# A change to a kernel

A Trainium2 kernel in raw Bass. Each change is traced through the code before it is run; then its result is given, and at the end why.

## The inputs

From the reference program:

~~~python
D_MODEL = 1024
BATCH = 1
SEQ = 256
DEPTH = 1
EPS = 1e-5
HYENA_WIDTH = D_MODEL // 2
SHORT_CONV = 3
FILTER_EMB_DIM = 17
FILTER_BANDS = (FILTER_EMB_DIM - 1) // 2
FILTER_HIDDEN = 64
DECAY_TARGET = 1e-2
FAST_DECAY_PCT = 0.3
SLOW_DECAY_PCT = 1.5
ATTN_HEADS = 4
ATTN_HEAD_DIM = 64
ATTN_V_DIM = 2 * ATTN_HEAD_DIM
ATTN_WIDTH = ATTN_HEADS * ATTN_V_DIM
Q_BLOCK = 128
N_BRANCHES = 2
IN_COLS = 3 * HYENA_WIDTH + 3 * ATTN_WIDTH + N_BRANCHES * D_MODEL
N_EXPERTS = 32
TOP_K = 4
D_EXPERT = D_MODEL
SWIGLU_LIMIT = 7.0
SWIGLU_ALPHA = 1.702
EXPERT_BLOCK = 256
kernel_name = "hybrid_hyena_diffattn_moe_adaln"
~~~

The reference program's inputs, by name, type and shape:

~~~text
x: float32 [1, 256, 1024]
c: float32 [1, 1024]
w_ada: float32 [1, 1024, 6144]
b_ada: float32 [1, 6144]
norm_mix_g: float32 [1, 1024]
w_in: float32 [1, 1024, 5120]
b_in: float32 [1, 5120]
hy_conv_w: float32 [1, 3, 1536]
hy_conv_b: float32 [1, 1536]
filt_w1: float32 [1, 17, 64]
filt_b1: float32 [1, 64]
filt_w2: float32 [1, 64, 64]
filt_b2: float32 [1, 64]
filt_w3: float32 [1, 64, 64]
filt_b3: float32 [1, 64]
filt_w4: float32 [1, 64, 1024]
filt_freq: float32 [1, 64]
hy_d_skip: float32 [1, 512]
lambda_qk: float32 [1, 4, 64]
attn_subln_g: float32 [1, 128]
w_hy_out: float32 [1, 512, 1024]
w_attn_out: float32 [1, 512, 1024]
w_mix_out: float32 [1, 1024, 1024]
norm_ffn_g: float32 [1, 1024]
w_router: float32 [1, 1024, 32]
b_router: float32 [1, 32]
w_gate_up: float32 [1, 32, 1024, 2048]
b_gate_up: float32 [1, 32, 2048]
w_down: float32 [1, 32, 1024, 1024]
b_down: float32 [1, 32, 1024]
final_norm_g: float32 [1024]
~~~

## The kernel

This version passes the check below. Parts that the changes do not touch are left out, as marked.

~~~python
import math
from contextlib import ExitStack
import concourse.bass as bass
from concourse import mybir
F32 = mybir.dt.float32
I32 = mybir.dt.int32
ALU = mybir.AluOpType
ACT = mybir.ActivationFunctionType
AX = mybir.AxisListType
P = 128
D = 1024
L = 256
TT = L // P
KD = D // P
# ... lines 15 to 17 left out
E = 32
# ... lines 19 to 21 left out
ITEMS = 48
EXTRA = ITEMS - E
# ... lines 24 to 29 left out
for _name, _w in (("ident", P), ("tri", P), ("iota", P), ("ones", P), ("lane", 1), ("lane32", 1), ("erev", E), ("odd", 8), ("quad", E),
                  ("item", ITEMS), ("dist", TT * L)):
# ... lines 32 to 34 left out
def host_tables():
# ... lines 36 to 64 left out
    put("item", np.arange(ITEMS)[None, :])
# ... lines 66 to 70 left out
def build(nc, a, out):
    with ExitStack() as ctx:
# ... lines 73 to 86 left out
        table_i = ctx.enter_context(nc.sbuf_tensor("table_i", [1, 64], I32))
        ps = ctx.enter_context(nc.psum_tensor("ps", [P, 8, 512], F32))
# ... lines 89 to 102 left out
        NJ, NC = 4, 2
        y = b_down = span("prm", 0, D)
# ... lines 105 to 165 left out
        ef = tiny(ITEMS)
        ohI = tiny(ITEMS + 2)
# ... lines 168 to 175 left out
        hTp = at("ht", 0, 1024).rearrange("p (k s) -> p k s", k=KD)
# ... lines 177 to 192 left out
        def sem(name):
            return ctx.enter_context(nc.semaphore(name))
        names = """tab_in x_in prm_in filt_in decay_in dft_in inv_in ada_in lam_in bv_in br_in wr_in gain_in
# ... lines 196 to 204 left out
            consumed tr_done sc_done ga_done pt_done
            g_rdy sig_rdy act_rdy actT_rdy y_rdy ga_sb pt_sb sel_rdy wt_rdy mask_rdy
            sc_tile fin_sq fin_rdy dve_step act_step dve_loop pool_step""".split()
        S = {n: sem(n) for n in names}
        s_front = [sem(f"front_in{j}") for j in range(6)]
        s_slot = [sem(f"slot_in{k}") for k in range(10)]
        s_last = [sem(f"last_down_in{c}") for c in range(4)]
# ... lines 212 to 227 left out
        blocks = [("ada", 0, j) for j in range(4)]
        for j in range(6):
            blocks.append(("in", j, 0))
            if j in ada_after:
                g, pair = ada_after[j]
                blocks += [("ada", g, 2 * pair), ("ada", g, 2 * pair + 1)]
        blocks += [("in", j, 0) for j in range(6, 10)] + [("hy", 0, 0), ("att", 0, 0), ("mix", 0, 0), ("mix", 1, 0)]
        where = {b: n for n, b in enumerate(blocks)}
        def block_source(b):
            kind, i, j = b
            if kind == "ada":
                return w_ada[0, 256 * j:256 * (j + 1), 2048 * i:2048 * (i + 1)].rearrange("(k p) n -> p k n", p=P)
            if kind == "in":
                return w_in[0, :, 512 * i:512 * (i + 1)].rearrange("(k p) n -> p k n", p=P)
            if kind == "hy":
                return a["w_hy_out"][0].rearrange("(k p) n -> p k n", p=P)
            if kind == "att":
                return a["w_attn_out"][0].rearrange("(k p) n -> p k n", p=P)
            return a["w_mix_out"][0, 512 * i:512 * (i + 1), :].rearrange("(k p) n -> p k n", p=P)
        def block_view(b):
            kind = b[0]
            k = {"ada": 2, "in": 8, "hy": 4, "att": 4, "mix": 4}[kind]
            return ring[where[b] % 6].rearrange("p (k n) -> p k n", k=k)
        w_gu, w_dn = a["w_gate_up"], a["w_down"]
        in8, in9, hy, att, mix0, mix1 = (ring[where[b] % 6] for b in blocks[-6:])
# ... lines 253 to 278 stand in the diff
            def wait_used(b):
                kind, i, j = b
                if kind == "ada":
                    sp.wait_ge(S["ada_used"], 4 * i + j + 1)
                elif kind == "in":
                    sp.wait_ge(S["u_ps"], 2 * i + 2)
                elif kind == "mix":
                    sp.wait_ge(S["mix_ps"], i + 3)
                else:
                    sp.wait_ge(S["pj_ps"], KD)
            sp.dma_start(at("tab"), a["t_small"]).then_inc(S["tab_in"], 16)
            sp.wait_ge(S["prm_zero"], 1)
            rows = lambda v: v.rearrange("(r n) -> r n", n=P)
            pieces = [(C_C, 8, rows(a["c"][0])), (C_BHY, 20, rows(a["b_in"][0, 0:2560])),
                      (C_BG, 16, rows(a["b_in"][0, 3072:5120])),
                      (C_W, 36, a["hy_conv_w"][0].rearrange("j (r n) -> (j r) n", n=P)), (C_CB, 12, rows(a["hy_conv_b"][0])),
                      (C_DS, 4, rows(a["hy_d_skip"][0])), (C_SG, 1, a["attn_subln_g"])]
            for r0, n, src in pieces:
                sp.dma_start(prm[r0:r0 + n, :], src).then_inc(S["prm_in"], 16)
            for r, name in ((C_F, "filt_b1"), (C_F + 1, "filt_b2"), (C_F + 2, "filt_b3"), (C_F + 3, "filt_freq")):
                sp.dma_start(prm[r:r + 1, 0:64], a[name]).then_inc(S["prm_in"], 16)
            for n, b in enumerate(blocks):
                if n >= 6:
                    wait_used(blocks[n - 6])
                sp.dma_start(block_view(b), block_source(b)).then_inc(s_front[n % 6], 16)
                if n == 0:
                    sp.dma_start(decay, a["t_decay"].rearrange("s (t p) c -> p s t c", p=P)).then_inc(S["decay_in"], 16)
                elif n == 2:
                    sp.dma_start(dft, a["t_dft"].rearrange("(t p) f -> p t f", p=P)).then_inc(S["dft_in"], 16)
            def gate_up(place_, expert, j):
                dst, landed, _ = place_
                src = w_gu[expert, j] if isinstance(expert, int) else w_gu[bass.ds(expert, 1), j]\
                    .rearrange("o p n -> p (o n)")
                sp.dma_start(dst, src).then_inc(landed, 16)
            def down(place_, expert, c):
                dst, landed, _ = place_
                src = w_dn[expert, c] if isinstance(expert, int) else w_dn[bass.ds(expert, 1), c]\
                    .rearrange("o p n -> p (o n)")
                sp.dma_start(dst, src).then_inc(landed, 16)
            wait_used(blocks[-6])
            gate_up(place(0, 0), 0, 0)
            sp.wait_ge(S["s_ps"], 2 * HEADS)
            gate_up(place(0, 1), 0, 1)
            wait_used(blocks[-5])
# ... lines 323 to 369 stand in the diff
                    sp.wait_ge(S["fin_rdy"], 2 * t + h + 1)
                    sp.dma_start(out[0, t * P:(t + 1) * P, 512 * h:512 * (h + 1)], fin[:, t, 512 * h:512 * (h + 1)])\
                        .then_inc(S["out_done"], 16)
            sp.wait_ge(S["out_done"], 16 * TT * 2)
        @block.gpsimd
        def _(pool):
            nc.gpsimd.memset(prm, 0.0).then_inc(S["prm_zero"], 1)
            pool.wait_ge(S["filt_sb"], TT)
            nc.gpsimd.memset(at("qm"), 0.0).then_inc(S["qm_zero"], 1)
            pool.wait_ge(S["kB_ps"], 2)
            nc.gpsimd.memset(uraw[:, :, 0:1], 0.0).then_inc(S["pad_zero"], 1)
            nc.gpsimd.memset(uraw[:, :, 257:258], 0.0).then_inc(S["pad_zero"], 1)
            pool.wait_ge(S["bc_sb"], 6)
            for t in range(TT):
                pool.wait_ge(S["xs_rdy"], t + 1)
                nc.gpsimd.tensor_tensor(xn[:, t, :], xn[:, t, :], gsB, ALU.mult).then_inc(S["pool_step"], 1)
                pool.wait_ge(S["pool_step"], t + 1)
                nc.gpsimd.tensor_tensor(xn[:, t, :], xn[:, t, :], shB, ALU.add).then_inc(S["h2_rdy"], 1)
        @block.tensor
        def _(pe):
            mm = pe.matmul
            def bank(b, n=512, o=0):
                return ps[:, b, o:o + n]
            def front_in(b):
# ... lines 394 to 462 left out
            def unit(n):
                blk, half = n // 2, n % 2
# ... lines 465 to 472 left out
                if blk == 5:
                    for k in range(KD):
                        last = mm(bank(b), hT[:, k, half * P:(half + 1) * P], w[:, k, :],
                                  start=(k == 0), stop=(k == KD - 1))
                else:
                    for c in range(2):
                        cc = 2 * half + c
# ... lines 480 to 616 left out
            def residual_turned(b, t, half):
                for kk in range(4):
                    k = 4 * half + kk
# ... lines 620 to 650 left out
                for h in range(2):
                    last = mm(bank(2 * t + h), ident, x[:, t, h * 512:(h + 1) * 512],
                              start=True, stop=False, skip_group_check=True)
            last.then_inc(S["res_ps"], 1)
            pe.wait_ge(S["m_rdy"], 1)
            mm(bank(5, 32, 128), tri, M[:, 0, :], start=True, stop=True)
            mm(bank(5, 32, 160), ones, M[:, 0, :], start=True, stop=False)
            mm(bank(5, 32, 160), tri, M[:, 1, :], start=False, stop=True).then_inc(S["rank_ps"], 1)
            mm(bank(4, 32, 0), ones, M[:, 0, :], start=True, stop=False)
            mm(bank(4, 32, 0), ones, M[:, 1, :], start=False, stop=True)
            for t in range(TT):
                last = mm(ps[0:32, 4, 128:256], M[:, t, :], ones, start=(t == 0), stop=(t == TT - 1))
            last.then_inc(S["cnt_ps"], 1)
            def gather(p):
                pe.wait_ge(S["sel_rdy"], p + 1)
                for half in range(2):
                    b = 7 - half
                    for kk in range(4):
                        k = 4 * half + kk
                        for t in range(TT):
                            last = mm(bank(b, 128, kk * 128), xn[:, t, k * P:(k + 1) * P], Sel[:, t, :],
                                      start=(t == 0), stop=(t == TT - 1))
                    last.then_inc(S["ga_done"], 1)
            def gate_up(p, s):
                for h in range(2):
# ... lines 676 to 682 stand in the diff
                    for kk in range(2):
                        k = 2 * j + kk
                        for b in range(2):
                            for h in range(2):
                                o = kk * 2048 + b * 1024 + h * 512
                                last = mm(ps[64 * h:64 * h + 64, 4 + b, :], hTp[:, k, s * 64:(s + 1) * 64],
                                          w[:, o:o + 512], start=False, stop=(k == KD - 1))
                    last.then_inc(S["consumed"], 1)
            def act_transpose():
                for j in range(4):
                    last = pe.transpose(bank(7, 128, j * 128), act_o[:, j * P:(j + 1) * P], ident)
                last.then_inc(S["tr_done"], 1)
            def down(pieces):
                n = KD // len(pieces)
                for c, (rows, landed, count) in enumerate(pieces):
                    pe.wait_ge(landed, count)
                    for qq in range(n):
                        q = n * c + qq
                        lhs = actT[:, q % 4, (q // 4) * 64:(q // 4) * 64 + 64]
                        for h in range(2):
                            last = mm(ps[64 * h:64 * h + 64, 6, :], lhs,
                                      rows[:, qq * D + h * 512:qq * D + (h + 1) * 512],
                                      start=(q == 0), stop=(q == 7))
                    if q % 4 == 3:
                        last.then_inc(S["consumed"], 1)
            def scatter(stop):
                for t in range(TT):
                    for h in range(2):
                        last = mm(bank(2 * t + h), Pw[:, t, :], y[:, h * 512:(h + 1) * 512],
                                  start=False, stop=stop, skip_group_check=True)
                    if stop and t < TT - 1:
                        last.then_inc(S["sc_tile"], 1)
                last.then_inc(S["sc_done"], 1)
            def place_weights():
                for t in range(TT):
                    last = pe.transpose(bank(7, 128, t * 128), Wt[:, t, :], ident)
                last.then_inc(S["pt_done"], 1)
            pe.wait_ge(S["gub_in"], 32)
            pe.wait_ge(S["h2_rdy"], TT)
            gather(0)
            pe.wait_ge(S["cnt_sb"], 2)
            mm(bank(5, 48, 384), cntT2[0:E, :], tri[0:E, 0:48], start=True, stop=True).then_inc(S["ex_ps"], 1)
            pe.wait_ge(S["mask_rdy"], 1)
            pe.wait_ge(S["ga_sb"], 2)
            gate_up(0, 0)
            pe.wait_ge(S["g_all"], TOPK)
            for t in range(TT):
                last = pe.transpose(ps[0:32, 6, 128 * t:128 + 128 * t], G[:, t, :], ident)
            last.then_inc(S["gt_ps"], 1)
            pe.wait_ge(S["gt_sb"], 1)
            pe.wait_ge(S["bd_sb"], 1)
            for t in range(TT):
# ... lines 735 to 780 stand in the diff
        @block.scalar
        def _(act):
            A = nc.scalar.activation
            step = Steps(act, S["act_step"])
            for dst, name in ((zT[0:17, :], a["t_z"]), (w1[0:17, :], a["filt_w1"][0]), (w2[0:64, :], a["filt_w2"][0]),
                              (w3[0:64, :], a["filt_w3"][0]), (w4[0:64, :], a["filt_w4"][0])):
                act.dma_start(dst, name).then_inc(S["filt_in"], 16)
            act.dma_start(x, a["x"][0].rearrange("(t p) d -> p t d", p=P)).then_inc(S["x_in"], 16)
            for q in range(4):
                act.dma_start(adr[0][32 * q:32 * q + 32, :], a["b_ada"][0, 512 * q:512 * (q + 1)].partition_broadcast(32))\
                    .then_inc(S["gain_in"], 16)
            for r0, name in ((0, "norm_ffn_g"), (64, "norm_mix_g")):
                for h in range(2):
                    act.dma_start(gain[r0 + 32 * h:r0 + 32 * h + 32, :],
                                  a[name][0, 512 * h:512 * (h + 1)].partition_broadcast(32)).then_inc(S["gain_in"], 16)
            act.dma_start(at("lam"), a["lambda_qk"][0].rearrange("a b -> (a b)").partition_broadcast(P))\
                .then_inc(S["lam_in"], 16)
            def bias_rows(g):
                for q in range(4):
                    o = g * 2048 + q * 512
                    act.dma_start(adr[g][32 * q:32 * q + 32, :], a["b_ada"][0, o:o + 512].partition_broadcast(32))\
                        .then_inc(S["ada_in"], 16)
            act.wait_ge(S["prmT_sb"], 1)
            sig(act, A(at("cs", 0, 8), prmT[:, C_C:C_C + 8], ACT.Sigmoid), "sig_c", 1)
            def sine(n):
                act.wait_ge(S[f"ang_{n}"], 1)
                A(hid[0:64, :], ang[0:64, :], ACT.Sin).then_inc(S[f"hid_{n}"], 1)
# ... lines 808 to 810 left out
            for t in range(TT):
                A(xn[:, t, :], x[:, t, :], ACT.Square, accum_out=ss[:, t:t + 1]).then_inc(S["x_sq"], 1)
# ... lines 813 to 815 left out
            for b in range(2):
                act.dma_start(sel_bias[E * b:E * b + E, :], a["b_gate_up"][0, :, D * b:D * (b + 1)]).then_inc(S["gub_in"], 16)
# ... lines 818 to 820 left out
            sig(act, A(lam2, lam2, ACT.Exp), "lam_e", 1)
            act.dma_start(wr, a["w_router"][0].rearrange("(k p) e -> p k e", p=P)).then_inc(S["wr_in"], 16)
            act.wait_ge(S["kA_ps"], 1)
            step(A(kA[:, 0, :], ps[:, 6, :], ACT.Copy))
            step(A(kN, ps[:, 6, :], ACT.Copy))
            sig(act, A(kA[:, 1, :], ps[:, 7, :], ACT.Copy), "kA_sb", 1)
            act.wait_ge(S["mc_sb"], 1)
            act.wait_ge(S["xT_ps"], 1)
            for k in range(KD // 2, KD):
                last = A(hT[:, k, :], ps[:, k // 2, (k % 2) * 256:(k % 2) * 256 + 256], ACT.Identity,
                         scale=modc[:, 0, 2 + k // 4, k % 4:k % 4 + 1], bias=modc[:, 0, k // 4, k % 4:k % 4 + 1])
            last.then_inc(S["h1_act"], 1)
            def evacuate(n):
                act.wait_ge(S["u_ps"], n + 1)
                for c in range(2):
                    src = ps[:, n % 3, c * 256:(c + 1) * 256]
                    i = 2 * n + c
                    if n < 6:
                        last = A(uraw[:, i, 1:257], src, ACT.Identity, bias=col(C_BHY + i))
                    elif n < 8:
                        h = i - 12
                        for r in range(2):
                            last = A(qm[64 * r:64 * r + 64, h, r, :], src[64 * r:64 * r + 64, :], ACT.Identity,
                                     bias=col(C_BQ + h, 64 * r, 64 * r + 64))
                    elif n < 10:
                        last = A(kT[:, i - 16, :], src, ACT.Identity, bias=col(C_BK + i - 16))
                    else:
                        last = A(gate_hy[:, i - 24, :], src, ACT.Sigmoid, bias=col(C_BG + i - 24))
# ... lines 849 to 853 left out
            for t in range(TT):
                act.wait_ge(S["vt_ps"], t + 1)
                A(vtc[:, t, :], ps[:, 3 + t, :], ACT.Copy).then_inc(S["vt_sb"], 1)
            for n in range(12, 16):
                evacuate(n)
            def every_partition(dst, g, q):
                for r in range(4):
                    last = A(dst[32 * r:32 * r + 32, :], adr[g][32 * q:32 * q + 32, :], ACT.Copy)
# ... lines 862 to 865 left out
            for j in range(2 * HEADS):
                act.wait_ge(S["negm_rdy"], j + 1)
                for c in range(2):
                    last = A(sc[j % 2][:, c, :], sc[j % 2][:, c, :], ACT.Exp, scale=0.125,
# ... lines 870 to 875 left out
                if j % 2:
                    m = j // 2
                    act.wait_ge(S["u_ps"], 17 + m)
                    for c in range(2):
                        last = A(gate_at[2 * m + c], ps[:, m % 3, c * 256:(c + 1) * 256], ACT.Identity,
                                 bias=col(C_BG + 8 + 2 * m + c))
                    last.then_inc(S["u_sb"], 1)
                if j in (4, 7):
# ... lines 884 to 887 left out
                    A(at("bv"), ps[:, 6 + t, :], ACT.Square).then_inc(S["o_sq"], 1)
            for n, g in enumerate((at("uc", 2048, 1024), at("ur", 2048, 1024))):
                act.wait_ge(S["u_sb"], 16 + 2 * n)
                A(g, g, ACT.Sigmoid).then_inc(S["gat_rdy"], 1)
# ... lines 892 to 900 left out
            def row_squares(t):
                act.wait_ge(S["x1_rdy"], 2 * t + 2)
                A(xn[:, t, :], x[:, t, :], ACT.Square, accum_out=ss[:, t:t + 1]).then_inc(S["x1_sq"], 1)
            def rows_over_norm(t):
                act.wait_ge(S["rs_rdy"], t + 1)
                A(xn[:, t, :], x[:, t, :], ACT.Copy, scale=rs[:, t:t + 1]).then_inc(S["xs_rdy"], 1)
            def part_copy(t):
                act.wait_ge(S["part_ps"], t + 1)
                A(part[:, t * P:(t + 1) * P], ps[:, 4, 0:P], ACT.Copy).then_inc(S["part_sb"], 1)
            row_squares(0)
            rows_over_norm(0)
            act.wait_ge(S["x1T_ps"], 2)
            A(hT[:, 0:4, P:2 * P], ps[:, 6, :].rearrange("p (k t) -> p k t", k=4), ACT.Copy).then_inc(S["x1T_act"], 1)
            part_copy(0)
            row_squares(1)
            part_copy(1)
            rows_over_norm(1)
            act.wait_ge(S["top_rdy"], 1)
            A(gexp, gexp, ACT.Exp).then_inc(S["top_exp"], 1)
            def sigmoid(i):
                act.wait_ge(S["g_rdy"], i + 1)
                A(s_sb, g_sb, ACT.Sigmoid, scale=1.702).then_inc(S["sig_rdy"], 1)
            def act_copy(i):
                act.wait_ge(S["tr_done"], i + 1)
# ... lines 925 to 941 stand in the diff
                else:
                    act.wait_ge(S["sc_done"], n_pairs)
                for h in range(2):
                    A(junk[:, 512 * (2 * t + h):512 * (2 * t + h + 1)], ps[:, 2 * t + h, :], ACT.Square,
                      accum_out=ss4[:, 2 * t + h:2 * t + h + 1]).then_inc(S["fin_sq"], 1)
        @block.vector
        def _(v):
            V = nc.vector
            step = Steps(v, S["dve_step"])
            def rstd(dst, src, n, done=None):
                w = dst.shape[1]
                m, t = nwt[:, 0:w], nwt[:, 4:4 + w]
                step(V.tensor_scalar(m, src, 1.0 / n, EPS, ALU.mult, ALU.add))
                step(V.tensor_scalar(dst.bitcast(I32), m.bitcast(I32), -0.5, float(0x5F3759DF), ALU.mult, ALU.add))
                for n in range(3):
                    step(V.scalar_tensor_tensor(t, dst, -0.5, dst, ALU.mult, ALU.mult))
                    step(V.tensor_tensor(t, t, m, ALU.mult))
                    last = V.scalar_tensor_tensor(dst, t, 1.5, dst, ALU.add, ALU.mult)
                    if n < 2 or done is None:
                        step(last)
                if done is not None:
                    last.then_inc(done, 1)
            v.wait_ge(S["prmT_ps"], 1)
            sig(v, V.tensor_copy(prmT, ps[:, 3, 0:128]), "prmT_sb", 1)
# ... lines 966 to 995 left out
            rstd(rs, ss, D)
# ... lines 997 to 1155 left out
            for t in range(TT):
# ... lines 1157 to 1167 left out
                rstd(rs[:, t:t + 1], ss[:, t:t + 1], D, S["rs_rdy"])
# ... lines 1169 to 1188 left out
            for t in range(TT):
                for e in range(2):
                    last = V.tensor_scalar(Sel[:, t, e * SLOTS:(e + 1) * SLOTS], iota[:, 0:SLOTS],
                                           rank[:, t, e:e + 1], M[:, t, e:e + 1], ALU.is_equal, ALU.mult)
                    if (t, e) == (TT - 1, 1):
                        v.wait_ge(S["dve_step"], step.n)
                        last.then_inc(S["sel_rdy"], 1)
                    else:
                        step.start(last)
            def rows_of(p):
                src = ohI[:, bass.ds(p * 2, 2)] if not isinstance(p, int) else ohI[:, 2 * p:2 * p + 2]
                V.tensor_copy(mask, src.unsqueeze(2).to_broadcast([P, 2, SLOTS])).then_inc(S["mask_rdy"], 1)
            rows_of(0)
# ... lines 1202 to 1222 left out
            def activate(i, done, st):
                v.wait_ge(S["consumed"], done)
                sig(v, V.tensor_scalar(g_sb, ps[:, 4, :], 7.0, None, ALU.min), "g_rdy", i + 1)
                st(V.tensor_scalar(u_sb, ps[:, 5, :], 7.0, -7.0, ALU.min, ALU.max))
                st(V.scalar_tensor_tensor(t_sb, u_sb, 1.0, g_sb, ALU.add, ALU.mult))
                v.wait_ge(S["sig_rdy"], i + 1)
                V.tensor_tensor(act_o, t_sb, s_sb, ALU.mult).then_inc(S["act_rdy"], 1)
            def select(st):
                for k in range(TOPK):
                    for t in range(TT):
                        s = pk[:, k, t:t + 1]
                        if k == 0:
                            ins = V.tensor_scalar(Sel[:, t, :], iota, s, None, ALU.is_equal)
                        else:
                            ins = V.scalar_tensor_tensor(Sel[:, t, :], iota, s, Sel[:, t, :], ALU.is_equal, ALU.add)
                        if k == TOPK - 1 and t == TT - 1:
                            ins.then_inc(S["sel_rdy"], 1)
                        else:
                            st(ins)
            def weigh(st):
                for k in range(TOPK):
                    for t in range(TT):
                        dst = Wt if k == 0 else Wtmp
                        st(V.tensor_scalar(dst[:, t, :], iota, pk[:, k, t:t + 1], gk[:, k, t:t + 1],
                                           ALU.is_equal, ALU.mult))
                    if k == TOPK - 1:
                        V.tensor_tensor(Wt, Wt, Wtmp, ALU.add).then_inc(S["wt_rdy"], 1)
                    elif k:
                        st(V.tensor_tensor(Wt, Wt, Wtmp, ALU.add))
            def advance(st):
                st(V.tensor_scalar(pk, pk, -128.0, None, ALU.add))
            def y_copy(done, s):
                v.wait_ge(S["consumed"], done)
                for h in range(2):
                    last = V.tensor_tensor(y[64 * s:64 * s + 64, 512 * h:512 * (h + 1)], ps[64 * h:64 * h + 64, 6, :],
                                           gate2B[64 * h:64 * h + 64, 512 * h:512 * (h + 1)], ALU.mult)
                last.then_inc(S["y_rdy"], 1)
# ... lines 1260 to 1266 stand in the diff
                        .then_inc(S["ga_sb"], 1)
            def placed(p):
                v.wait_ge(S["pt_done"], p + 1)
                V.tensor_copy(Pw.rearrange("p t q -> p (t q)"), ps[:, 7, 0:256]).then_inc(S["pt_sb"], 1)
            gathered(0)
            positions()
            v.wait_ge(S["top_exp"], 1)
            step(V.tensor_tensor(gsum, gexp[:, 0, :], gexp[:, 1, :], ALU.add))
            step(V.tensor_tensor(gsum, gsum, gexp[:, 2, :], ALU.add))
            step(V.tensor_tensor(gsum, gsum, gexp[:, 3, :], ALU.add))
            step(V.reciprocal(gden, gsum))
            step(V.tensor_tensor(gk, gexp, gden.unsqueeze(1).to_broadcast([P, TOPK, TT]), ALU.mult))
            for k in range(TOPK):
                g2 = gk[:, k, :].unsqueeze(2).to_broadcast([P, TT, E])
                if k == 0:
                    sig(v, V.tensor_tensor(G, oh[:, 0, :, :], g2, ALU.mult), "g_all", 1)
                else:
                    step(V.tensor_tensor(wrk, oh[:, k, :, :], g2, ALU.mult))
                    sig(v, V.tensor_tensor(G, G, wrk, ALU.add), "g_all", k + 1)
            step(V.tensor_tensor(cmpI, inc.unsqueeze(1).to_broadcast([P, EXTRA, E]),
                                 tab("item")[:, 0:EXTRA].unsqueeze(2).to_broadcast([P, EXTRA, E]), ALU.is_le))
            step(V.tensor_reduce(ef[:, E:ITEMS], cmpI, AX.X, ALU.add))
            step(V.tensor_scalar(ef[:, E:ITEMS], ef[:, E:ITEMS], float(E - 1), None, ALU.min))
            step(V.memset(ohI[:, ITEMS:ITEMS + 2], 0.0))
            step(V.tensor_scalar(ohI[:, E:ITEMS], ef[:, E:ITEMS], lane, None, ALU.is_equal))
            step(V.tensor_scalar(tmpe[:, 0:8], tab("odd"), exc[:, 40:41], None, ALU.is_le))
            step(V.tensor_reduce(pairs_f[:, 0:1], tmpe[:, 0:8], AX.X, ALU.add))
            step(V.tensor_scalar(pairs_f[:, 0:1], pairs_f[:, 0:1], float(E // 2), None, ALU.add))
            sig(v, V.tensor_copy(table_i[0:1, 0:ITEMS], ef[0:1, :]), "tables", 1)
            for n in range(1, 3):
                step(V.tensor_scalar(pairs_f[:, n:n + 1], pairs_f[:, 0:1], -float(n), None, ALU.add))
            sig(v, V.tensor_copy(table_i[0:1, 48:51], pairs_f[0:1, 0:3]), "tables", 2)
# ... lines 1299 to 1334 stand in the diff
                step(V.tensor_tensor(ss[:, t:t + 1], ss4[:, 2 * t:2 * t + 1], ss4[:, 2 * t + 1:2 * t + 2], ALU.add))
                rstd(rs[:, t:t + 1], ss[:, t:t + 1], D)
                for h in range(2):
                    V.scalar_tensor_tensor(fin[:, t, 512 * h:512 * (h + 1)], ps[:, 2 * t + h, :], rs[:, t:t + 1],
                                           fgB[:, 512 * h:512 * (h + 1)], ALU.mult, ALU.mult).then_inc(S["fin_rdy"], 1)
def kernel(**inputs):
    import numpy as np
    import concourse.bacc as bacc
    from concourse.bass_utils import run_bass_kernel_spmd
    nc = bacc.Bacc("TRN2", target_bir_lowering=False, num_devices=1, dynamic_dma_scratch_size=1024)
    arrays, aps = {}, {}
    for name, value in list(inputs.items()) + list(host_tables().items()):
        v = np.asarray(value)
        if name == "w_gate_up":
            v = v[0].reshape(E, 4, 2, P, 2 * FE).transpose(0, 1, 3, 2, 4).reshape(E, 4, P, 4 * FE)
        elif name == "w_down":
            v = v[0].reshape(E, 2, 4, P, D).transpose(0, 1, 3, 2, 4).reshape(E, 2, P, 4 * D)
        v = np.ascontiguousarray(v)
        arrays["in_" + name] = v
        aps[name] = nc.dram_tensor("in_" + name, v.shape, mybir.dt.from_np(v.dtype), kind="ExternalInput").ap()
    out = nc.dram_tensor("out_0", (1, L, D), F32, kind="ExternalOutput").ap()
    build(nc, aps, out)
    r = run_bass_kernel_spmd(nc, [arrays], core_ids=[0])
    return r.results[0]["out_0"]
~~~

## The check

Each version is built for the chip and then run in the instruction-level simulator with its race detector on. The run must end, and the outputs must be finite and agree with the reference within bounds. A version can fail by a data race, a semaphore race, a deadlock, NaN or inf, wrong values, a read of memory that it has not written, or a refusal by the build. The simulator fills memory that was never written with NaN and refuses most reads of bytes that still belong to an earlier tile.

## Change 1, to the kernel above

~~~diff
--- before.py
+++ after.py
@@ -253,26 +253,22 @@
         slots = [in8, span("dft", 0, 4096), in9, hy, att, span("ur", 4096, 4096), mix0, mix1,
                  span("ur", 0, 4096), span("x", 0, 4096)]
         NS = len(slots)
-        A0, DB, B0, DA, PAIR = 0, NJ, NJ + NC, 2 * NJ + NC, 2 * (NJ + NC)
+        A0, DA, B0, DB, PAIR = 0, NJ, NJ + NC, 2 * NJ + NC, 2 * (NJ + NC)
         FIXED = E // 2 - 1
-        def block_at(p, i):
-            return PAIR * (p - 1) + NS + i if p else i
-        last_slot = [block_at(FIXED, i) % NS for i in range(DA)] + [block_at(FIXED, DB + c) % NS for c in range(NC)]
-        uses_before = [sum(n % NS == k for n in range(block_at(FIXED, 0))) for k in range(NS)]
+        fixed_slot = [(PAIR * FIXED + i) % NS for i in range(DB)]
+        uses_before = [sum(n % NS == k for n in range(PAIR * FIXED)) for k in range(NS)]
         def place(p, i):
             if isinstance(p, int):
-                n = block_at(p, i)
+                n = PAIR * p + i
                 return slots[n % NS], s_slot[n % NS], 16 * (n // NS + 1)
-            k = last_slot[i]
-            per = last_slot.count(k)
-            before = last_slot[:i].count(k)
-            return slots[k], s_slot[k], p * (16 * per) + 16 * (uses_before[k] + before + 1 - FIXED * per)
+            k = fixed_slot[i]
+            return slots[k], s_slot[k], p * 16 + 16 * (uses_before[k] + 1 - FIXED)
+        def piece(c):
+            return slots[fixed_slot[DA + c // 2]][:, 2048 * (c % 2):2048 * (c % 2 + 1)]
         def used(p, i):
-            return block_at(p, i) if isinstance(p, int) else p * PAIR + (NS - PAIR + i)
-        final_slot = [block_at(FIXED + 1, c) % NS for c in range(NC)]
-        last_row = [slots[final_slot[c // 2]][:, 2048 * (c % 2):2048 * (c % 2 + 1)] for c in range(4)]
-        fgB = slots[last_slot[0]][:, 0:D]
-        junk = slots[last_slot[1]][:, 0:2048]
+            return p * PAIR + i
+        fgB = slots[fixed_slot[A0]][:, 0:D]
+        junk = slots[fixed_slot[A0 + 1]][:, 0:2048]
         block = ctx.enter_context(nc.Block())
         @block.sync
         def _(sp):
@@ -323,47 +319,54 @@
             gate_up(place(0, 2), 0, 2)
             wait_used(blocks[-4])
             gate_up(place(0, 3), 0, 3)
-            gate_up(place(0, 4), 1, 0)
+            down(place(0, DA), 0, 0)
             sp.wait_ge(S["pj_sb"], KD)
-            gate_up(place(0, 5), 1, 1)
+            down(place(0, DA + 1), 0, 1)
             sp.dma_start(b_down[0:E, :], a["b_down"][0]).then_inc(S["bd_in"], 16)
             wait_used(blocks[-2])
-            gate_up(place(0, 6), 1, 2)
+            gate_up(place(0, B0), 1, 0)
             wait_used(blocks[-1])
-            gate_up(place(0, 7), 1, 3)
+            gate_up(place(0, B0 + 1), 1, 1)
             sp.wait_ge(S["mix_ps"], 4)
-            down(place(0, 8), 0, 0)
+            gate_up(place(0, B0 + 2), 1, 2)
             sp.wait_ge(S["res_ps"], 1)
             sp.wait_ge(S["xs_rdy"], TT)
             sp.wait_ge(S["bc_sb"], 8)
-            down(place(0, 9), 0, 1)
-            def pair_of(p, e_a, e_prev, e_b):
+            gate_up(place(0, B0 + 3), 1, 3)
+            def free(p, i):
+                sp.wait_ge(S["consumed"], used(p, i - NS + 1))
+            def pair_of(p, e_a, e_b):
                 for j in range(NJ):
-                    sp.wait_ge(S["consumed"], used(p, A0 + j - NS + 1))
+                    free(p, A0 + j)
                     gate_up(place(p, A0 + j), e_a, j)
                 for c in range(NC):
-                    sp.wait_ge(S["consumed"], used(p, DB + c - NS + 1) if isinstance(p, int) else used(p, DA + c - PAIR + 1))
-                    down(place(p, DB + c), e_prev, c)
+                    free(p, DA + c)
+                    down(place(p, DA + c), e_a, c)
                 for j in range(NJ):
-                    sp.wait_ge(S["consumed"], used(p, B0 + j - NS + 1))
+                    free(p, B0 + j)
                     gate_up(place(p, B0 + j), e_b, j)
-                for c in range(NC):
-                    sp.wait_ge(S["consumed"], used(p, DA + c - NS + 1) if isinstance(p, int) else used(p, DB + c + 1))
-                    down(place(p, DA + c), e_a, c)
+                if isinstance(p, int):
+                    for c in range(NC):
+                        free(p, DB + c)
+                        down(place(p, DB + c), e_b, c)
+                else:
+                    for c in range(4):
+                        sp.wait_ge(S["consumed"], used(p, DA + c // 2 + 1))
+                        sp.dma_start(piece(c), w_dn[bass.ds(e_b, 1), c // 2, :, 2048 * (c % 2):2048 * (c % 2 + 1)]
+                                     .rearrange("o p n -> p (o n)")).then_inc(s_last[c], 16)
             def expert_of(index):
                 return sp.value_load(table_i[0:1, bass.ds(index, 1)], min_val=0, max_val=E - 1)
+            for c in range(NC):
+                free(0, DB + c)
+                down(place(0, DB + c), 1, c)
             for p in range(1, FIXED):
-                pair_of(p, 2 * p, 2 * p - 1, 2 * p + 1)
+                pair_of(p, 2 * p, 2 * p + 1)
             sp.wait_ge(S["tables"], 2)
             n_pairs = sp.value_load(table_i[0:1, 48:49], min_val=E // 2, max_val=ITEMS // 2)
             with sp.Fori(FIXED, n_pairs) as p:
-                pair_of(p, expert_of(p * 2), expert_of(p * 2 - 1), expert_of(p * 2 + 1))
+                pair_of(p, expert_of(p * 2), expert_of(p * 2 + 1))
             q = sp.value_load(table_i[0:1, 49:50], min_val=E // 2 - 1, max_val=ITEMS // 2 - 1)
-            e_b = expert_of(q * 2 + 1)
-            sp.wait_ge(S["consumed"], used(q, A0 + NJ))
-            for c in range(4):
-                sp.dma_start(last_row[c], w_dn[bass.ds(e_b, 1), c // 2, :, 2048 * (c % 2):2048 * (c % 2 + 1)]
-                             .rearrange("o p n -> p (o n)")).then_inc(s_last[c], 16)
+            sp.wait_ge(S["consumed"], used(q, DA))
             sp.dma_start(fgB, a["final_norm_g"][:].partition_broadcast(P)).then_inc(S["fg_in"], 16)
             for t in range(TT):
                 for h in range(2):
@@ -676,7 +679,7 @@
                     for b in range(2):
                         mm(ps[64 * h:64 * h + 64, 4 + b, :], mask[E * b:E * b + E, s, :],
                            sel_bias[E * b:E * b + E, h * 512:(h + 1) * 512], start=True, stop=False)
-                first = (B0 if s else A0) if not isinstance(p, int) or p else NJ * s
+                first = B0 if s else A0
                 for j in range(NJ):
                     w, landed, count = place(p, first + j)
                     pe.wait_ge(landed, count)
@@ -735,46 +738,45 @@
                 for h in range(2):
                     mm(bank(2 * t + h), GT[0:E, t * P:(t + 1) * P], b_down[0:E, h * 512:(h + 1) * 512],
                        start=False, stop=False, skip_group_check=True)
-            pe.wait_ge(S["act_rdy"], 1)
-            act_transpose()
-            gate_up(0, 1)
-            pe.wait_ge(S["actT_rdy"], 1)
-            down([place(0, 2 * NJ + c) for c in range(NC)])
-            pe.wait_ge(S["act_rdy"], 2)
-            act_transpose()
-            pe.wait_ge(S["actT_rdy"], 2)
-            pe.wait_ge(S["wt_rdy"], 1)
-            place_weights()
-            def pair_of(p):
-                pe.wait_ge(S["y_rdy"], p * 2 - 1)
-                pe.wait_ge(S["pt_sb"], p)
-                gather(p)
-                pe.wait_ge(S["mask_rdy"], p + 1)
-                pe.wait_ge(S["ga_sb"], p * 2 + 2)
-                gate_up(p, 0)
-                pe.wait_ge(S["actT_rdy"], p * 2)
-                down([place(p, DB + c) for c in range(NC)])
+            def down_a(p):
                 pe.wait_ge(S["act_rdy"], p * 2 + 1)
                 act_transpose()
-                gate_up(p, 1)
-                pe.wait_ge(S["y_rdy"], p * 2)
-                scatter(False)
                 pe.wait_ge(S["actT_rdy"], p * 2 + 1)
                 down([place(p, DA + c) for c in range(NC)])
+            def gate_up_b(p):
+                gate_up(p, 1)
+                gather(p + 1)
+            def down_b(p):
+                pe.wait_ge(S["ga_sb"], p * 2 + 3)
                 pe.wait_ge(S["act_rdy"], p * 2 + 2)
                 act_transpose()
                 pe.wait_ge(S["actT_rdy"], p * 2 + 2)
                 pe.wait_ge(S["wt_rdy"], p + 1)
                 place_weights()
+                pe.wait_ge(S["ga_sb"], p * 2 + 4)
+                if isinstance(p, int):
+                    down([place(p, DB + c) for c in range(NC)])
+                else:
+                    down([(piece(c), s_last[c], p * 16 + 16 * (1 - FIXED)) for c in range(4)])
+            down_a(0)
+            gate_up_b(0)
+            down_b(0)
+            def pair_of(p):
+                pe.wait_ge(S["mask_rdy"], p + 1)
+                gate_up(p, 0)
+                pe.wait_ge(S["y_rdy"], p * 2)
+                pe.wait_ge(S["pt_sb"], p)
+                scatter(False)
+                down_a(p)
+                gate_up_b(p)
+                pe.wait_ge(S["y_rdy"], p * 2 + 1)
+                down_b(p)
             for p in range(1, FIXED):
                 pair_of(p)
             pe.wait_ge(S["tables"], 2)
             n_pairs = pe.value_load(table_i[0:1, 48:49], min_val=E // 2, max_val=ITEMS // 2)
             with pe.Fori(FIXED, n_pairs) as p:
                 pair_of(p)
-            last_pair = pe.value_load(table_i[0:1, 49:50], min_val=E // 2 - 1, max_val=ITEMS // 2 - 1)
-            pe.wait_ge(S["y_rdy"], last_pair * 2 + 1)
-            down([(last_row[c], s_last[c], 16) for c in range(4)])
             pe.wait_ge(S["y_rdy"], n_pairs * 2)
             pe.wait_ge(S["pt_sb"], n_pairs)
             scatter(True)
@@ -925,17 +927,22 @@
                 A(actT.rearrange("p j s -> p (j s)"), ps[:, 7, :], ACT.Copy).then_inc(S["actT_rdy"], 1)
             act.wait_ge(S["gt_ps"], 1)
             A(GT[0:E, :], ps[0:E, 6, 0:256], ACT.Copy).then_inc(S["gt_sb"], 1)
-            sigmoid(0)
-            act_copy(0)
-            sigmoid(1)
-            act_copy(1)
+            def gathered(p):
+                for half in range(2):
+                    act.wait_ge(S["ga_done"], p * 2 + (half + 1))
+                    A(hTp[:, 4 * half:4 * half + 4, :].rearrange("p k s -> p (k s)"), ps[:, 7 - half, :], ACT.Copy)\
+                        .then_inc(S["ga_sb"], 1)
+            def pair_of(p):
+                sigmoid(p * 2)
+                act_copy(p * 2)
+                sigmoid(p * 2 + 1)
+                gathered(p + 1)
+                act_copy(p * 2 + 1)
+            pair_of(0)
             act.wait_ge(S["tables"], 2)
             n_pairs = act.value_load(table_i[0:1, 48:49], min_val=E // 2, max_val=ITEMS // 2)
             with act.Fori(1, n_pairs) as p:
-                sigmoid(p * 2)
-                act_copy(p * 2)
-                sigmoid(p * 2 + 1)
-                act_copy(p * 2 + 1)
+                pair_of(p)
             for t in range(TT):
                 if t < TT - 1:
                     act.wait_ge(S["sc_tile"], t + 1)
@@ -1260,7 +1267,7 @@
             def gathered(p):
                 for half in range(2):
                     v.wait_ge(S["ga_done"], p * 2 + (half + 1))
-                    if half and isinstance(p, int):
+                    if half:
                         v.wait_ge(S["ex_ps"], 1)
                         step(V.tensor_copy(exc, ps[:, 5, 384:432]))
                     V.tensor_copy(hTp[:, 4 * half:4 * half + 4, :].rearrange("p k s -> p (k s)"), ps[:, 7 - half, :])\
@@ -1299,36 +1306,33 @@
             v.wait_ge(S["bc_sb"], 8)
             v.wait_ge(S["bd_in"], 16)
             sig(v, V.tensor_tensor(b_down[0:E, :], b_down[0:E, :], gate2B[0:E, :], ALU.mult), "bd_sb", 1)
-            activate(0, NJ, step)
-            weigh(step)
-            advance(step)
-            v.wait_ge(S["sel_rdy"], 1)
-            select(step)
-            activate(1, 2 * NJ, step)
-            y_copy(NS, 0)
-            rows_of(1)
-            placed(0)
+            def pair_of(p, st):
+                if isinstance(p, int):
+                    activate(0, used(0, DA), st)
+                else:
+                    y_copy(used(p, 0), 1)
+                    activate(p * 2, used(p, DA), st)
+                    v.wait_ge(S["pt_done"], p)
+                weigh(st)
+                v.wait_ge(S["wt_rdy"], p + 1)
+                advance(st)
+                v.wait_ge(S["ga_done"], p * 2 + 2)
+                select(st)
+                if not isinstance(p, int):
+                    v.wait_ge(S["sc_done"], p)
+                y_copy(used(p, B0), 0)
+                activate(p * 2 + 1, used(p, DB), st)
+                rows_of(p + 1)
+                placed(p)
+            pair_of(0, step)
             v.wait_ge(S["tables"], 2)
             n_pairs = v.value_load(table_i[0:1, 48:49], min_val=E // 2, max_val=ITEMS // 2)
             PER = 2 * 2 + (TOPK * TT + TOPK - 2) + 1 + (TOPK * TT - 1)
             with v.Fori(1, n_pairs) as p:
                 st = Steps(v, S["dve_loop"], p * PER - PER)
-                gathered(p)
-                activate(p * 2, used(p, DB), st)
-                y_copy(used(p, B0), 1)
-                v.wait_ge(S["pt_done"], p)
-                weigh(st)
-                v.wait_ge(S["wt_rdy"], p + 1)
-                advance(st)
-                v.wait_ge(S["ga_done"], p * 2 + 2)
-                select(st)
-                activate(p * 2 + 1, used(p, DA), st)
-                v.wait_ge(S["sc_done"], p)
-                y_copy(used(p, PAIR), 0)
-                rows_of(p + 1)
-                placed(p)
+                pair_of(p, st)
                 assert st.n == PER, (st.n, PER)
-            y_copy(used(n_pairs, NC), 1)
+            y_copy(used(n_pairs, 0), 1)
             v.wait_ge(S["fg_in"], 16)
             for t in range(TT):
                 v.wait_ge(S["fin_sq"], 2 * t + 2)
~~~

### Trace

1. Hunks in order.
 - Constants: DA=4, B0=6, DB=10, PAIR=12. `place`, `piece` and `used` are renumbered over the ten slots, and `fgB` and `junk` move to slots 0 and 1.
 - Sync queue: the down weights of an expert follow its gate/up. In the loop the second expert's down goes in four pieces into slots 4 and 5 on `s_last`.
 - PE `gate_up`: `first` is simplified.
 - PE pair body: `down_a`, `gate_up_b` (which now ends with `gather(p + 1)`) and `down_b`. Banks 4 to 7, with `y_rdy`, `ga_sb`, `sel_rdy`, `pt_sb`.
 - ACT: takes over `gathered(p+1)`, reading banks 7 and 6 and writing `hTp`.
 - DVE `gathered`: the int test is dropped.
 - DVE pair body: reordered `weigh`, `select`, `y_copy`.

2. Block numbers. With NS=10 and FIXED=15, `fixed_slot` is (180+i)%10, that is 0 to 9. `uses_before` is 18 for each slot. At p=15 `place` gives 240+16*4 = 304 = 19*16, the nineteenth use, and at p=16 it gives 320. Each of slots 0 to 9 gets one `s_slot` increment of 16 per loop trip, so the landed counts agree. For `s_last`, p=15 gives 16 and p=16 gives 32, and each piece is loaded once per trip. These counts close.

3. `consumed` counts. `gate_up` gives 4, `down` with two pieces gives 2, and `down` with four pieces has n=2, with increments at q=3 and q=7, again 2. A pair is 12 in both forms. `activate(0, used(0, DA), st)` waits 4, `y_copy(used(p, B0), 0)` waits 6 at p=0, and the second activate waits 10. At p=1 `y_copy(used(p, 0), 1)` waits 12. These agree.

4. Start-up loads. Slots 0 to 5 keep their order behind the same waits. Slots 6 and 7 (mix0, mix1) come after `wait_used(blocks[-2])` and `[-1]`, slot 8 after `mix_ps` 4, slot 9 (the x span) after `res_ps`, `xs_rdy` and `bc_sb`. `free(0, DB)` waits `consumed` 1 for slot 0 and then 2 for slot 1. At p=1, A0 is n=12 in slot 2 and waits 3, which is block 2 consumed. In the fixed range n-NS+1 is exactly the previous user.

5. Loop reuse of slots 4 and 5. At p=15, `free(15, 4)` waits 180+4-9 = 175. The previous user of slot 4 is n=174, so that is right. Then pieces 0 and 1 go into slot 4 after `used(15, 5)` = 185, and PE consumes them in `down_b(15)`, reaching 191. If there is a trip p=16, does its DA load wait for 191? `free(16, 4)` waits 192-5 = 187, which is only the first B0 block of pair 15. The earlier sync waits of the trip are 183 to 186, none reaching 191. The load of slot 4 is then unordered with the PE reads of pieces 0 and 1, and with those pieces' own DMA writes. The Trainium skill (DMA: Bandwidth & Descriptors) says that two DMAs through one queue are not ordered without the completion semaphore. Slot 5 has the same fault, 188 against 192. This needs `n_pairs` of at least 17, so it depends on whether some expert overflows 64 slots, and the inputs' routing is not shown.

6. PE bank 6 in pair 0. `down_a(0)` ends with `down(...)` into `ps[64 * h:64 * h + 64, 6, :]`. The reader is DVE `y_copy(used(0, B0), 0)`, which reads `ps[64 * h:64 * h + 64, 6, :]` and then increments `y_rdy` to 1. Next on PE is `gate_up_b(0)`: `gate_up(0, 1)` on banks 4 and 5, then `gather(1)`. There `b = 7 - half` makes the second half write bank 6 with `start=(t == 0)`. Does anything make that write wait for `y_copy`?

7. Waits before that write. `gather(1)` waits `sel_rdy` 2. The DVE order in `pair_of` is activate, `weigh`, `advance`, wait `ga_done`, `select(st)`, and only then `y_copy(used(p, B0), 0)`. The `sel_rdy` increment is on the last instruction of `select`, so it says nothing about the later `y_copy`. `gate_up(0, 1)` waits only `landed` counts, and the loads behind them (slots 6 to 9) depend on no `y_rdy`. `actT_rdy` 1 precedes `down_a`'s matmuls. The first wait touching this copy is `act_rdy` 2 in `down_b(0)`, after `gather(1)`; the added `y_rdy` wait in `pair_of` also stands between `gate_up_b(p)` and `down_b(p)`. The removed body had `pe.wait_ge(S["y_rdy"], p * 2 - 1)` ahead of `gather(p)`; its replacement comes too late.

8. Could timing or the queue cover it? The copy and the gather are on different engines. The Trainium skill (PSUM) says that a PE write against a VectorE read in one bank and quadrant collides, and asks for a semaphore guard by bank. `gate_up(0, 1)` has 32 wide matmuls (4 blocks × 2 × 2 × 2) between them, so the copy may usually finish first, but that is duration and not order. For p≥1 the DVE also waits `sc_done` p before the copy; that scatter is before `down_a(p)` on PE and adds no edge toward `gather(p+1)`. The gap therefore recurs in every pair.

9. Bank 7. `down_a` waits `actT_rdy` 2p+1, after ACT has read the transposes, so gather's bank 7 write is safe. `down_b` waits `ga_sb` 2p+3 before transposing into bank 7 and `actT_rdy` 2p+2 before `place_weights`. `pt_sb` p is waited before the next transposes. `down_b`'s bank 6 write has `ga_sb` 2p+4 and the finished copy behind `act_rdy`. All close.

10. `hTp`, `mask`, `y`, `Pw`. ACT writes `hTp` after `ga_done` 2p+3, later on PE than `gate_up(p, 1)`. `rows_of(p+1)` follows `consumed` 12p+10. `y` rows 0 to 63 and `Pw` are rewritten after `sc_done` p. Rows 64 to 127 are rewritten in trip p after `sc_done` p-1 from the prior trip. These close.

11. Progress. DVE `select` for pair 0 needs `ga_done` 2, already given, so `gather(1)` can run. `sigmoid(1)` needs `g_rdy` 2, which needs `consumed` 10 from `gate_up(0, 1)`. ACT then takes `ga_done` 3 and 4, and PE waits `ga_sb` 3 and 4 after that. PER is unchanged: two `activate` steps per expert plus weigh, advance and select. No cycle is seen. `ga_sb` passes from DVE (2) to ACT (3 onward) through PE order, so no semaphore race appears.

12. Weighing. The bank 6 overlap of `gather(1)` with `y_copy` is unordered on every schedule from pair 0, and comes first. The reload of slots 4 and 5 in the dynamic loop is a second data race where a second trip exists, and could also spoil values. Both faults are of one kind. The forecast is a data race report, first on PSUM bank 6.

Verdict before the run: it fails with a data race (chance of passing: 4 in 100).

### Result

The version failed with a data race.

~~~text
PsumBankConflict: PSUM bank conflict (core 0): PE WRITE(ps) and the earlier DVE READ(ps) both use PSUM bank 6, partitions 0-31, and nothing orders them: the earlier instruction is DVE instruction #398 and engine PE is only synchronized with DVE instructions through #397.
Prior Instruction I-5201 : DVE TensorTensor wait:S[consumed]>=6 out=[dt.float32@arena_set+53906:[[56156, 64], [1, 512]]] in=[dt.float32@ps_set+3072:[[4096, 64], [1, 512]], dt.float32@arena_set+50712:[[56156, 64], [1, 512]]] op=AluOpType.mult 
Current Instruction I-1586 :  PE Matmult out=[dt.float32@ps_set+3072:[[4096, 128], [1, 128]]] in=[dt.float32@arena_set+44568:[[56156, 128], [1, 128]], dt.float32@arena_set+42008:[[56156, 128], [1, 128]]] start_tensor_calc=True stop_tensor_calc=False tile_size=(128, 128) tile_position=(0, 0) 
~~~

## Trying a fix

Steps 6 and 7 found this: DVE #398 (I-5201, `consumed` >= 6) is pair 0's `y_copy`; I-1586 is `gather(1)` at offset 3072, bank 6. PE knows only #397. `y_rdy` 2p+1 must precede `gather`. Step 5's reload of slots 4 and 5 is mended too.

~~~diff
--- before.py
+++ after.py
@@ -341,5 +341,5 @@
                     gate_up(place(p, A0 + j), e_a, j)
                 for c in range(NC):
-                    free(p, DA + c)
+                    sp.wait_ge(S["consumed"], used(p, DA + c - NS + 1 if isinstance(p, int) else c - 1))
                     down(place(p, DA + c), e_a, c)
                 for j in range(NJ):
@@ -746,4 +746,5 @@
             def gate_up_b(p):
                 gate_up(p, 1)
+                pe.wait_ge(S["y_rdy"], p * 2 + 1)
                 gather(p + 1)
             def down_b(p):
@@ -770,5 +771,4 @@
                 down_a(p)
                 gate_up_b(p)
-                pe.wait_ge(S["y_rdy"], p * 2 + 1)
                 down_b(p)
             for p in range(1, FIXED):
~~~

The moved wait orders every `y_copy` of the first expert before bank 6 is rewritten. That copy needs only `consumed` 12p+6, `sc_done` p and `ga_done` 2p+2, all given earlier on PE, so no cycle arises. Loop loads of slots 4 and 5 now wait for 12p-1 and 12p, which follow the pieces' last reads and need no later load. The new places of `fgB` and `junk` against left-out spans such as `fin` remain a risk. Chance of passing: 85 in 100.

The patched version passed the check.

The run confirms that the moved wait removes the reported race; it does not show that the reload wait was needed on the check's inputs. The patched version was not run on a chip, and the reload hunk was not tested alone. The fault is cured. The wait also holds the bank 7 half of `gather(p + 1)`, an overlap given up, and at p=15 loads wait for 179 and 180 where 175 and 176 suffice. "needs only" is false: `y_copy` also follows `sig_rdy`, and from pair 1 `pt_done`.

## Why change 1 failed

The rule is in the Trainium skill's PSUM page: accesses by two engines to one bank and quadrant need a semaphore between them, raised only once the access that must come first is complete. Before the change, a wait for `y_rdy` stood ahead of each loop `gather(p)`. By that page an overlap on a chip raises `PSUM_COLLISION`, and a late read could also find gathered data. Whether the two meet in time was not run.

The trace in hindsight. Steps 6 and 7 decided it. Step 7 is false in "The first wait touching this copy is `act_rdy` 2": `down_b(0)` first waits for `ga_sb` 3, which ACT raises after `sigmoid(1)`, whose `g_rdy` 2 DVE signals after `y_copy`. That wait too follows `gather(1)`, so the finding stands. Step 8's count of 32 leaves out the four bias matmuls that open banks 4 and 5 from `sel_bias`: `gate_up(0, 1)` has 36 wide matmuls. Its argument does not rest on the count.

Step 5's second fault was not reported. The patched version does not have it: at p=16 it waits for 191 and 192, where the failing code waited for 187 and 188. Whether the test's inputs reach p=16 is not shown.

To carry over. When a change moves an access to a PSUM bank that another engine also uses in the same quadrant, check that the later access stands behind a wait that can pass only after the earlier access is complete. A semaphore raised by the instruction just ahead of the earlier access does not cover it.
